# A change to a kernel

A Trainium2 kernel in Tile. Each change is traced through the code before it is run; then its result is given, and at the end why.

## The inputs

From the reference program:

~~~python
D_MODEL = 1024
BATCH = 1
SEQ = 256
DEPTH = 2
MEM_LEN = 256
HEAD_DIM = D_MODEL // 16
H_NA = 6
H_DIL = 6
H_MEM = 4
W_NA = H_NA * HEAD_DIM
W_DIL = H_DIL * HEAD_DIM
W_MEM = H_MEM * HEAD_DIM
MIX_WIDTH = W_NA + W_DIL + W_MEM
IN_WIDTH = 3 * W_NA + 3 * W_DIL + W_MEM
GRID_W = 64
NA_KH = 8
NA_KW = 16
NA_QROWS = 2
RPB_H = 2 * NA_KH - 1
RPB_W = 2 * NA_KW - 1
DIL_CFG = ((128, 1), (512, 4), (2048, 16))
DIL_QBLOCK = 128
ROPE_THETA = 10000.0
D_FF = 2816
N_EXPERTS = 8
TOP_K = 2
D_FF_EXPERT = 3584
MOE_BLOCK = 256
N_DENSE = (DEPTH + 1) // 2
N_MOE = DEPTH // 2
RMS_EPS = 1e-6
NEG_INF = -1e30
kernel_name = "hybrid_na_dilated_mem_moe_encoder"
_drawn_inputs = setup_inputs
def setup_inputs(seed: int = 0) -> dict:
    key = jax.random.key(seed)
    ks = jax.random.split(key, 24)
    f32 = jnp.float32
    def nrm(k, shape, scale):
        return jax.random.normal(k, shape, f32) * scale
    def gain(k, shape):
        return 1.0 + 0.05 * jax.random.normal(k, shape, f32)
    return {
        "x": nrm(ks[0], (BATCH, SEQ, D_MODEL), 1.0),
        "mem": nrm(ks[1], (BATCH, MEM_LEN, D_MODEL), 1.0),
        "g_attn": gain(ks[2], (DEPTH, D_MODEL)),
        "w_in": nrm(ks[3], (DEPTH, D_MODEL, IN_WIDTH), D_MODEL ** -0.5),
        "g_qk_na": gain(ks[4], (DEPTH, 2, HEAD_DIM)),
        "rpb_na": nrm(ks[5], (DEPTH, H_NA, RPB_H, RPB_W), 0.1),
        "g_qk_dil": gain(ks[6], (DEPTH, 2, HEAD_DIM)),
        "g_mem": gain(ks[7], (DEPTH, D_MODEL)),
        "w_mem_kv": nrm(ks[8], (DEPTH, D_MODEL, 2 * W_MEM), D_MODEL ** -0.5),
        "g_qk_mem": gain(ks[9], (DEPTH, 2, HEAD_DIM)),
        "g_out": gain(ks[10], (DEPTH, MIX_WIDTH)),
        "w_out": nrm(ks[11], (DEPTH, MIX_WIDTH, D_MODEL), MIX_WIDTH ** -0.5),
        "g_ffn": gain(ks[12], (DEPTH, D_MODEL)),
        "w_gate_dense": nrm(ks[13], (N_DENSE, D_MODEL, D_FF), D_MODEL ** -0.5),
        "w_up_dense": nrm(ks[14], (N_DENSE, D_MODEL, D_FF), D_MODEL ** -0.5),
        "w_down_dense": nrm(ks[15], (N_DENSE, D_FF, D_MODEL), D_FF ** -0.5),
        "w_router": nrm(ks[16], (N_MOE, D_MODEL, N_EXPERTS), D_MODEL ** -0.5),
        "w_gate_moe": nrm(ks[17], (N_MOE, N_EXPERTS, D_MODEL, D_FF_EXPERT), D_MODEL ** -0.5),
        "w_up_moe": nrm(ks[18], (N_MOE, N_EXPERTS, D_MODEL, D_FF_EXPERT), D_MODEL ** -0.5),
        "w_down_moe": nrm(ks[19], (N_MOE, N_EXPERTS, D_FF_EXPERT, D_MODEL), D_FF_EXPERT ** -0.5),
    }
def setup_inputs(seed=0):
    import zlib
    import numpy as np
    out = dict(_drawn_inputs(seed))
    spreads = {}
    factors = {}
    for name, (base, spread) in spreads.items():
        noise = np.random.default_rng([zlib.crc32(name.encode()), seed]).standard_normal(out[name].shape)
        drawn = base * np.exp(spread * noise) if base else spread * noise
        out[name] = __import__('jax').numpy.asarray(drawn.astype(out[name].dtype))
    for name, factor in factors.items():
        out[name] = (out[name] * factor).astype(out[name].dtype)
    return out
~~~

## The kernel

This version passes the check below. Parts that the changes do not touch are left out, as marked.

~~~python
import math
from contextlib import ExitStack
import concourse.bass as bass
import concourse.tile as tile
from concourse import mybir
from concourse._compat import with_exitstack
F32 = mybir.dt.float32
F32R = mybir.dt.float32r
BF16 = mybir.dt.bfloat16
I32 = mybir.dt.int32
AF = mybir.ActivationFunctionType
ALU = mybir.AluOpType
AX = mybir.AxisListType
D = 1024
T = 256
KT = D // 128
NT = T // 128
HD = 64
H_NA, H_DIL, H_MEM = 6, 6, 4
W_NA, W_DIL, W_MEM = H_NA * HD, H_DIL * HD, H_MEM * HD
GRID_W = 64
ROWS = T // GRID_W
NA_KH, NA_KW = 8, 16
RPB_H, RPB_W = 2 * NA_KH - 1, 2 * NA_KW - 1
DFF = 2816
NE = 8
DFE = 3584
EPS = 1e-6
CAP = 128
NEG = -1e30
C_ID, C_MADD, C_ROPE, C_LNC = 0, 128, 192, 448
C_IOTA = C_LNC + 2 * T
C_LT, C_NUM, C_ROWS, C_TRI, C_END = C_IOTA + 128, C_IOTA + 192, C_IOTA + 200, C_IOTA + 206, C_IOTA + 334
@with_exitstack
def encoder_kernel(ctx: ExitStack, tc: tile.TileContext, a: dict, consts: bass.AP, out: bass.AP):
    nc = tc.nc
    PSUM = bass.MemoryType.PSUM
    SPL, AHEAD = 3, 2
    const = ctx.enter_context(tc.tile_pool(name="const", bufs=1, reuse_waits="tile"))
    h = const.tile([128, NT, D], F32, name="h")
    cs = const.tile([128, 128], F32, name="cs")
    ones = const.tile([128, 1], F32, name="ones")
    gt = const.tile([128, 72], F32, name="gt")
    gq8 = const.tile([128, 8], F32, name="gq8")
# ... lines 45 to 47 left out
    G_ATTN, G_MEM, G_OUT, G_FFN, G_NA, G_QM = 0, 16, 32, 48, 64, 68
    groups = []
    raws = [const.tile([128, 2048], F32, name=f"raw{i}") for i in range(3)]
    his = [const.tile([128, 2048], F32R, name=f"whi{i}", tag=f"whi{i}") for i in range(SPL)]
    los = [const.tile([128, 2048], F32R, name=f"wlo{i}", tag=f"wlo{i}") for i in range(SPL)]
    slots, sent = [], [None]
    raw, spl, whole, free, once = {}, {}, list(raws), [], []
    pos_ = {"dma": 0, "split": 0, "use": 0, "end": 1 << 30, "most": 1 << 30}
    def wmat(ap, c0, n, kk=4):
        v = ap.rearrange("(k p) n -> p k n", p=128)
        return [v[:, i:i + kk, c0:c0 + n] for i in range(0, KT, kk)]
    def wrows(ap, k0, k1):
        v = ap.rearrange("(k p) n -> p k n", p=128)
        return [v[:, i:min(i + 2, k1), :] for i in range(k0, k1, 2)]
    def shaped(t, g):
        return t[:, :g.shape[1] * g.shape[2]].rearrange("p (a b) -> p a b", a=g.shape[1])
    def load(dst, src):
        with tc.issue_after(sent[0]) if sent and sent[0] else ExitStack():
            dma = nc.sync.dma_start(dst, src)
        if sent:
            sent[0] = dma.ins
    def halves(t):
        return [t[:, :1024], t[:, 1024:]]
# ... lines 71 to 84 left out
    def issue_split(engine=None):
        i = pos_["split"]
        t = raw.pop(i)
        g = groups[i]
        slot = (his[i % SPL], los[i % SPL]) if i < n_dense else slots[(i - n_dense) % len(slots)]
        hi, lo = (shaped(x, g) for x in slot)
        pieces = 2 if i < n_dense else 1
        w = g.shape[1] * g.shape[2] // pieces
        for c in range(pieces):
            x, xh, xl = (v[:, c * w:(c + 1) * w] for v in (t, *slot))
            nc.scalar.activation(xh, x, AF.Copy)
            (engine or nc.vector).tensor_tensor(xl, x, xh.bitcast(F32), op=ALU.subtract)
        spl[i] = (hi, lo)
        pos_["split"] += 1
        if any(t is x for x in once) and pos_["dma"] + len(free) >= n_dense + ONCE:
            pass
        elif i < pos_["end"]:
            (whole if i < n_dense else free).append(t)
            fill()
        else:
            raw[i] = t
    def next_group(ahead=None):
        i = pos_["use"]
        if ahead is None:
            ahead = AHEAD if i < n_dense else len(slots) - 1
        while pos_["split"] < min(len(groups), i + 1 + ahead, pos_["most"]):
            issue_split()
        pos_["use"] += 1
        return spl.pop(i)
    def more_raw(tag):
        if tag == "u":
            t = const.tile([128, 4096], F32, name="rawu", tag="u")
            whole.extend([t[:, :2048], t[:, 2048:]])
        else:
            whole.extend(const.tile([128, 2048], F32, name=f"raw{tag}{i}", tag=f"{tag}{i}") for i in range(2))
        fill()
    def released(i):
        free.append(raw.pop(i))
        fill()
    O_DIL, O_MEM = 3 * W_NA, 3 * W_NA + 3 * W_DIL
# ... lines 125 to 160 left out
    NCH = DFE // 512
    groups += expert_groups(0, list(range(NCH)))
    def mm3(ps, xs, ws, start, stop):
        (xh, xl), (wh, wl) = xs, ws
        nc.tensor.matmul(ps, xh, wh, start=start, stop=False)
        nc.tensor.matmul(ps, xh, wl, start=False, stop=False)
        return nc.tensor.matmul(ps, xl, wh, start=False, stop=stop).ins
    def rsqrt(pool, dst, src, scale, n):
        shape = [128] + (n if isinstance(n, list) else [n])
        xv, y, t = (pool.tile(shape, F32, name=f"rs_{v}{math.prod(shape)}", tag=f"rs_{v}", bufs=2) for v in "xyt")
        E = nc.vector
        E.tensor_scalar(xv, src, scale, EPS, op0=ALU.mult, op1=ALU.add)
        E.tensor_scalar(y.bitcast(I32), xv.bitcast(I32), -0.5, float(0x5F3759DF), op0=ALU.mult, op1=ALU.add)
        for i in range(3):
            E.tensor_tensor(t, y, y, op=ALU.mult)
            E.scalar_tensor_tensor(t, t, -0.5, xv, op0=ALU.mult, op1=ALU.mult)
            E.scalar_tensor_tensor(dst if i == 2 else y, t, 1.5, y, op0=ALU.add, op1=ALU.mult)
    def row_rstd(pool, dst, src):
        ss = pool.tile([128, NT, 2], F32, name="ss", bufs=2)
        for part in range(4):
            last = square(pool.tile([128, D // 2], F32, name="junk"), ss, src, part)
        rstd_of(pool, dst, ss)
        return last
    def square(junk, ss, src, part):
        q, t = divmod(part, NT)
        return nc.scalar.activation(junk, src[:, t, q * 512:q * 512 + 512], AF.Square, accum_out=ss[:, t, q:q + 1]).ins
    def rstd_of(pool, dst, ss):
        nc.vector.tensor_tensor(ss[:, :, 0], ss[:, :, 0], ss[:, :, 1], op=ALU.add)
        rsqrt(pool, dst, ss[:, :, 0], 1.0 / D, NT)
    def gcol(base, l, k):
        return gt[:, base + 8 * l + k:base + 8 * l + k + 1]
    def dense():
        st = ExitStack()
        with st:
            dp = st.enter_context(tc.tile_pool(name="dense", bufs=1))
            psum = st.enter_context(tc.tile_pool(name="densep", bufs=1, space=PSUM))
            cd = dp.tile([128, C_IOTA - C_MADD], F32, name="cd")
            mh1 = const.tile([128, KT, T], F32R, name="mh1", tag="m0")
            ml1 = const.tile([128, KT, T], F32R, name="ml1", tag="m1")
            vm = [dp.tile([128, NT, W_MEM], F32, name=f"vm{l}") for l in range(2)]
            kmT = [dp.tile([128, 2, T], F32, name=f"kmT{l}") for l in range(2)]
            rs_m = dp.tile([128, NT], F32, name="rs_m")
# ... lines 203 to 207 left out
            warm = dp.tile([128, 1], F32, name="warm")
            nc.scalar.activation(warm, ones, AF.Exp)
            def bank(tag, bufs):
                return psum.tile([128, 512], F32, name=tag, tag=tag, bufs=bufs)
            def acc():
                return bank("acc", 3)
            def sbank():
                return bank("s", 2)
            def tr():
                return bank("tr", 2)
            def transposed(src, dst_h, dst_l, gbase, l):
                for k in range(KT):
                    pt = (sbank if k % 2 else tr)()
                    for t in range(NT):
                        nc.tensor.transpose(pt[:, t * 128:(t + 1) * 128], src[:, t, k * 128:(k + 1) * 128], ident)
                    g = gcol(gbase, l, k)
                    last = nc.scalar.activation(dst_h[:, k, :], pt[:, :T], AF.Copy, scale=g)
                    nc.vector.scalar_tensor_tensor(dst_l[:, k, :], pt[:, :T], g, dst_h[:, k, :].bitcast(F32),
                                                   op0=ALU.mult, op1=ALU.subtract)
                return tc.issue_after(last.ins)
# ... lines 228 to 241 left out
            def head_norm(pool, src, n, between=None):
                v = src.rearrange("p t (h d) -> p t h d", d=HD)
                sq = pool.tile([128, NT, 6, HD], F32, name="hn_sq", tag="hn", bufs=2)[:, :, :n]
                ss = pool.tile([128, NT, 6], F32, name="hn_ss", bufs=2)[:, :, :n]
                rs = pool.tile([128, NT, 6], F32, name="hn_rs", bufs=2)[:, :, :n]
                nc.scalar.activation(sq, v, AF.Square)
                nc.vector.reduce_sum(ss, sq, axis=AX.X)
                rsqrt(pool, rs, ss, 1.0 / HD, [NT, n])
                if between:
                    between()
                nc.vector.tensor_tensor(v, v, rs[:, :, :, None].to_broadcast([128, NT, n, HD]), op=ALU.mult)
            def to_heads(dst, src, c0, scale):
                pt = tr()
                for t in range(NT):
                    nc.tensor.transpose(pt[:, t * 128:(t + 1) * 128], src[:, t, c0:c0 + 128], ident)
                if scale is None:
                    nc.scalar.activation(dst, pt[:, :T], AF.Copy)
                else:
                    nc.scalar.activation(dst, pt[:, :T], AF.Copy, scale=scale)
            def halves_of_heads(pool, src, c0, scale, n):
# ... lines 262 to 264 left out
                if n is None:
                    hi, lo = (pool.tile([128, T], F32R, name=f"q{i}", bufs=2) for i in "hl")
                else:
                    both = pool.tile([128, 2, T], F32R, name="kk", tag=n)
# ... lines 269 to 277 left out
            def mem_keys(pool, l, xh, xl):
                km = pool.tile([128, NT, W_MEM], F32, name="km", tag="q_mem")
                def done(t, ps):
                    nc.scalar.activation(km[:, t, :], ps[:, :W_MEM], AF.Copy, scale=rs_m[:, t:t + 1])
                project(xh, xl, W_MEM, done)
                head_norm(pool, km, H_MEM)
                return km
            def mem_turn(l, km):
                for j in range(2):
                    to_heads(kmT[l][:, j, :], km, j * 128, gt[:, G_QM + 2 * l + 1:G_QM + 2 * l + 2])
            def mem_values(l, xh, xl):
                def done(t, ps):
                    nc.scalar.activation(vm[l][:, t, :], ps[:, :W_MEM], AF.Copy, scale=rs_m[:, t:t + 1])
                return project(xh, xl, W_MEM, done)
            def attention_layer(l):
                with ExitStack() as sa:
                    ap = sa.enter_context(tc.tile_pool(name=f"attn{l}", bufs=1, reuse_waits="tile"))
                    wk = ap
                    u = const.tile([128, KT, 2, T], F32R, name="u", tag="u")
                    uh, ul = u[:, :, 0, :], u[:, :, 1, :]
                    qk_dil = ap.tile([128, NT, 2 * W_DIL], F32, name="qk_dil")
                    qk_na = ap.tile([128, NT, 2 * W_NA], F32, name="qk_na")
                    v_dil = ap.tile([128, NT, W_DIL], F32, name="v_dil")
                    v_na = ap.tile([128, NT, W_NA], F32, name="v_na")
                    qmT = ap.tile([128, 2, T], F32, name="qmT")
                    rope = ap.tile([128, 2, NT, 2, HD], F32, name="rope")
                    gdil = ap.tile([128, 2, HD], F32, name="gdil")
                    rs_u = ap.tile([128, NT], F32, name="rs_u")
                    if l == 0:
                        mt = ap.tile([128, NT, D], F32, name="mt", tag="bias")
                        mh = ap.tile([128, KT, T], F32R, name="mh", tag="oh")
                        ml = ap.tile([128, KT, T], F32R, name="ml", tag="ol")
                        grow = ap.tile([72, 128], F32, name="grow", tag="sq", bufs=3)
# ... lines 311 to 332 left out
                    win = [ap.tile([128, H_NA // 2, span], F32, name=f"win{i}", tag=f"win{i}") for i in range(2)]
# ... lines 334 to 350 left out
                    bias = ap.tile([128, H_NA, 2 + ROWS, GRID_W], F32, name="bias", tag="bias")
# ... lines 352 to 361 left out
                    oh = ap.tile([128, KT, T], F32R, name="oh", tag="oh")
                    ol = ap.tile([128, KT, T], F32R, name="ol", tag="ol")
                    rs_o = ap.tile([128, 3, NT], F32, name="rs_o")
                    sqs = {}
                    def pair(j, q, k, scales=(None, None)):
                        return [halves_of_heads(wk, src, c0 + j * 128, sc, n)
                                for src, c0, sc, n in ((*q, scales[0], None), (*k, scales[1], f"win{j % 2}"))]
                    def attend(grp, pr, qT, kT, v, biases):
                        po, pTs = bank("o", 1), []
                        for j in range(2):
# ... lines 372 to 380 left out
                            mn = wk.tile([128, NT], F32, name="mn", bufs=4)
                            ls = wk.tile([128, NT], F32, name="ls", bufs=4)
                            p = wk.tile([128, NT, T], F32, name="p", bufs=3)
# ... lines 384 to 406 left out
                            pT = wk.tile([128, NT, T], F32, name="pT", bufs=2)
# ... lines 408 to 415 left out
                        sq = wk.tile([128, T], F32, name="sq", tag="sq", bufs=3)
# ... lines 417 to 424 left out
                    def group_rstd(grp, width):
                        pss = bank("o", 1)
                        for t in range(NT):
                            nc.tensor.matmul(pss[:, t:t + 1], sqs[grp][:, t * 128:(t + 1) * 128], ones,
                                             start=True, stop=True)
                        rsqrt(wk, rs_o[:, grp, :], pss[:, :NT], 1.0 / width, NT)
# ... lines 431 to 446 left out
                    def cols(dst, c0, n):
                        def done(t, ps):
                            nc.scalar.activation(dst[:, t, c0:c0 + n], ps[:, :n], AF.Copy, scale=rs_u[:, t:t + 1])
                        project(uh, ul, n, done)
                    def na_bias(hd):
                        return [bias[:, hd, 2 - 2 * t:2 - 2 * t + ROWS].rearrange("p a b -> p (a b)")
                                for t in range(NT)]
                    def dil_bias(hd):
                        return [lnc[:, t, :] for t in range(NT)]
                    for s in range(2):
                        cols(qk_dil, s * W_DIL, W_DIL)
                        x = qk_dil.rearrange("p t (s h d) -> p t s h d", s=2, d=HD)[:, :, s]
                        def turned():
                            t1 = wk.tile([128, NT, H_DIL, HD], F32, name="rp1", tag="hn", bufs=2)
                            rb = [rope[:, s, :, i, None, :].to_broadcast([128, NT, H_DIL, HD]) for i in range(2)]
                            nc.gpsimd.tensor_tensor(t1, x, rb[1], op=ALU.mult)
                            nc.vector.tensor_tensor(x, x, rb[0], op=ALU.mult)
                            hf = HD // 2
                            nc.vector.tensor_tensor(x[..., :hf], x[..., :hf], t1[..., hf:], op=ALU.add)
                            nc.vector.tensor_tensor(x[..., hf:], x[..., hf:], t1[..., :hf], op=ALU.add)
# ... lines 467 to 478 left out
                    q_mem = ap.tile([128, NT, W_MEM], F32, name="q_mem", tag="q_mem")
# ... lines 480 to 503 left out
            def dense_ffn():
                with ExitStack() as sf:
                    fp = sf.enter_context(tc.tile_pool(name="ffn", bufs=1, reuse_waits="tile"))
                    NF = DFF // 128
                    u = const.tile([128, KT, 2, T], F32R, name="u", tag="u")
                    uh, ul = u[:, :, 0, :], u[:, :, 1, :]
                    rs = fp.tile([128, NT], F32, name="rs")
# ... lines 511 to 513 left out
                    hTh = fp.tile([128, NF, T], F32R, name="hTh", tag="hTh")
                    hTl = fp.tile([128, NF, T], F32R, name="hTl", tag="hTl")
                    rsb = fp.tile([128, T], F32, name="rsb")
                    def turned_project(name):
                        wh, wl = next_group()
                        b = fp.tile([128, 2, T], F32, name="b", bufs=2)
                        d = fp.tile([128, 2, T], F32, name=name, bufs=2)
# ... lines 521 to 529 left out
                    rows = fp.tile([128, NT, 128], F32, name="rows")
# ... lines 531 to 533 left out
                    def gated(sg):
                        nc.vector.tensor_tensor(sg, sg, rb, op=ALU.mult)
                        nc.scalar.activation(sg, sg, AF.Silu)
                        nc.gpsimd.tensor_tensor(sg, sg, rb, op=ALU.mult)
# ... lines 538 to 572 left out
    def moe():
        with ExitStack() as st:
            mp = st.enter_context(tc.tile_pool(name="moe", bufs=1, reuse_waits="tile"))
            psum = st.enter_context(tc.tile_pool(name="moep", bufs=1, space=PSUM, reuse_waits="tile"))
            for i in range(RAW_MOE):
                whole.append(mp.tile([128, 2048], F32, name=f"rawm{i}"))
# ... lines 579 to 583 left out
            slots.append(halves(const.tile([128, 2048], F32R, name="wlast", tag=f"whi{b}")))
            def tr():
                return psum.tile([128, 512], F32, name="tr", bufs=2)
            def cb():
                return psum.tile([128, 512], F32, name="cb", bufs=2)
            ss = mp.tile([128, NT, 2], F32, name="ss")
            rs = mp.tile([128, NT], F32, name="rs")
            cm = mp.tile([128, C_TRI - C_IOTA], F32, name="cm")
            load(cm, consts[:, C_IOTA:C_TRI])
            tri = mp.tile([128, 128], F32, name="tri", tag="th", bufs=2)
            load(tri, consts[:, C_TRI:])
            hg = mp.tile([128, NT, D], F32, name="hg")
            gf = a["g_ffn"][1]
            load(hg[:, 1, :], bass.AP(tensor=gf.tensor, offset=gf.offset, ap=[[0, 128], [1, D]]))
            wr = mp.tile([128, KT, 32], F32, name="wr", tag="sg", bufs=2)
            padded = nc.gpsimd.memset(wr, 0.0)
            load(wr[:, :, :NE], a["w_router"][0].rearrange("(k p) e -> p k e", p=128))
            acc = mp.tile([128, 2048], F32, name="once")
            more = [mp.tile([128, 1024], F32, name="rawh"), *halves(acc)]
            once.extend(more[1:])
            phTs = [mp.tile([128, T], F32R, name=f"phT{i}") for i in range(3)]
            more += [mp.tile([128, 1024], F32, name="before", tag=v) for v in LATER]
# ... lines 606 to 612 left out
            whole.append(const.tile([128, 2048], F32, name="rawlast", tag=f"wlo{b}"))
            fill()
            junk = mp.tile([128, 512], F32, name="junk", tag="th", bufs=2)
# ... lines 616 to 621 left out
            hTs = [mp.tile([128, 4, T], F32, name=f"hT{i}", tag=f"x2{i}") for i in range(2)]
            more = psum.tile([128, 2, 512], F32, name="y", bufs=1)
# ... lines 624 to 635 left out
            pl = psum.tile([128, 512], F32, name="gu", bufs=2)
# ... lines 637 to 639 left out
            lgT = mp.tile([128, T], F32, name="lgT", tag="ph")
            def busy(ins, n, v=hTs[0][:, 0, :]):
                idle = psum.tile([128, 2, 512], F32, name="y", bufs=1)
                with tc.issue_after(ins):
                    for _ in range(n):
                        nc.tensor.matmul(idle[:, 0, :T], v[:, :128], v, start=True, stop=True)
# ... lines 646 to 649 left out
            lg = mp.tile([128, NT, NE], F32, name="lg")
# ... lines 651 to 655 left out
            first = mp.tile([128, NT, NE], F32, name="first")
            rank0 = mp.tile([128, NT], F32, name="rank0")
            selb0 = mp.tile([128, NT], BF16, name="selb0")
# ... lines 659 to 662 left out
            trib = mp.tile([128, 128], BF16, name="trib", tag="sg", bufs=2)
            oneb = mp.tile([128, 128], BF16, name="oneb", tag="tl", bufs=2)
            nc.vector.tensor_copy(trib, tri)
            nc.vector.memset(oneb, 1.0)
            def places(sel, n):
                pp = tr()
                nc.tensor.matmul(pp[:, 0:n], trib, sel[0], start=True, stop=True)
                nc.tensor.matmul(pp[:, n:2 * n], trib, sel[1], start=True, stop=False)
                nc.tensor.matmul(pp[:, n:2 * n], oneb, sel[0], start=False, stop=True)
                nc.tensor.matmul(pp[:, 2 * n:3 * n], oneb, sel[0], start=True, stop=False)
                return pp, nc.tensor.matmul(pp[:, 2 * n:3 * n], oneb, sel[1], start=False, stop=True)
            pp, placed = places([selb0[:, t:t + 1] for t in range(NT)], 1)
            busy(placed.ins, 1)
            pos0 = mp.tile([128, NT], F32, name="pos0")
            nc.vector.tensor_tensor(pos0, rank0, pp[:, :NT], op=ALU.add)
            regs = mp.tile([128, 2 * NE], I32, name="regs")
            nc.vector.tensor_copy(regs[:, 0:1], pp[:, NT:NT + 1])
            def places_of(i):
                return [mp.tile([128, KT, CAP], F32R, name=f"x{i}{j}", tag=f"x{i}{j}") for j in range(2)]
            xs = [places_of(0), None, places_of(2)]
            posS = mp.tile([128, NT, NE], F32, name="posS")
            gateS = mp.tile([128, NT, NE], F32, name="gateS")
            def one_hot(col, io, w=CAP):
                ph = mp.tile([128, NT, CAP], F32, name="ph", tag="ph")
                shape = [128, NT, CAP // w, w]
                nc.vector.tensor_tensor(ph.rearrange("p t (a b) -> p t a b", b=w),
                                        io[:, None, None, :w].to_broadcast(shape),
                                        (pos if col == 0 else posS)[:, :, col:col + 1, None].to_broadcast(shape),
                                        op=ALU.is_equal)
                return ph
            def turn_hot(ph, dst):
                pt = tr()
                for t in range(NT):
                    nc.tensor.transpose(pt[:, t * 128:(t + 1) * 128], ph[:, t, :], ident)
                nc.scalar.activation(dst, pt[:, :T], AF.Copy)
            def gather(col, first, slot, bank, between=None):
                io = cm[:, :128]
                if first:
                    io = mp.tile([128, 128], F32, name="io2", tag="eqm")
                    nc.vector.tensor_scalar(io, cm[:, :128], float(first), None, op0=ALU.add)
                at = pos0[:, :, None] if col == 0 else posS[:, :, col:col + 1]
                ph = mp.tile([128, NT, CAP], F32, name="ph", tag="ph")
# ... lines 705 to 723 left out
            m1 = mp.tile([128, NT], F32, name="m1")
            gtm = mp.tile([128, NT, NE, NE], F32, name="gtm")
            eqm = mp.tile([128, NT, NE, NE], F32, name="eqm")
            rank = mp.tile([128, NT, NE], F32, name="rank")
            sel = mp.tile([128, NT, NE], F32, name="sel")
            selb = mp.tile([128, NT, NE], BF16, name="selb")
# ... lines 730 to 732 left out
            def choices(ins):
                with tc.issue_after(ins):
                    nc.vector.tensor_tensor(gtm, lj, li, op=ALU.is_gt)
                    nc.vector.tensor_tensor(eqm, lj, li, op=ALU.is_equal)
                    nc.vector.tensor_tensor(eqm, eqm, lt[:, None].to_broadcast([128, NT, NE, NE]), op=ALU.mult)
                    nc.vector.tensor_tensor(gtm, gtm, eqm, op=ALU.add)
                    nc.vector.reduce_sum(rank, gtm, axis=AX.X)
                    nc.vector.tensor_scalar(selb, rank, 1.5, None, op0=ALU.is_lt)
                    nc.vector.tensor_scalar(sel, rank, 1.5, None, op0=ALU.is_lt)
                    nc.vector.reduce_max(m1, lg, axis=AX.X)
                return places([selb[:, t, :] for t in range(NT)], NE)[0]
            pp = gather(0, 0, 0, cb, choices)
            pos = mp.tile([128, NT, NE], F32, name="pos")
            nc.vector.scalar_tensor_tensor(pos.rearrange("p t e -> p (t e)"), sel.rearrange("p t e -> p (t e)"),
                                           -1024.0, pp[:, :2 * NE], op0=ALU.mult, op1=ALU.add)
            cnt = mp.tile([128, NE], F32, name="cnt")
            nc.vector.tensor_copy(cnt, pp[:, 2 * NE:3 * NE])
            gate = mp.tile([128, NT, NE], F32, name="gate")
            gs = mp.tile([128, NT], F32, name="gs")
            nc.vector.tensor_tensor(gate, lg, m1[:, :, None].to_broadcast([128, NT, NE]), op=ALU.subtract)
            for t in range(NT):
                last = nc.scalar.activation(gate[:, t, :], gate[:, t, :], AF.Exp, scale=rs[:, t:t + 1])
            with tc.issue_after(last.ins):
                nc.scalar.activation(m1[:, 0:1], ones, AF.Silu)
            nc.vector.tensor_tensor(gate, gate, sel, op=ALU.mult)
            nc.vector.reduce_sum(gs, gate, axis=AX.X)
            nc.vector.reciprocal(gs, gs)
            nc.vector.tensor_tensor(gate, gate, gs[:, :, None].to_broadcast([128, NT, NE]), op=ALU.mult)
            parts = []
            def spare(slot):
                return [v.rearrange("p k c -> p (k c)").rearrange("p (q n) -> p q n", q=2) for v in xs[slot]]
            def take(y, to=parts):
                yh, yl = to
                for q in range(2):
                    nc.scalar.activation(yh[:, q, :], y[q], AF.Copy)
                for q in range(2):
                    nc.vector.tensor_tensor(yl[:, q, :], y[q], yh[:, q, :].bitcast(F32), op=ALU.subtract)
            def combine(col, slot, bank, of=parts):
                yh, yl = of
                for q in range(2):
                    for t in range(NT):
                        pc = bank()
                        ts = slice(t * 128, t * 128 + 128)
                        pq = phTs[slot][:, ts]
                        nc.tensor.matmul(pc, pq, yh[:, q, :], start=True, stop=False)
                        nc.tensor.matmul(pc, pq, yl[:, q, :], start=False, stop=True)
                        hv = h[:, t, q * 512:q * 512 + 512]
                        nc.vector.scalar_tensor_tensor(hv, pc, gateS[:, t, col:col + 1], hv, op0=ALU.mult, op1=ALU.add)
            ov = out.rearrange("b (t p) d -> p (b t) d", p=128)
            ends = []
            def finish(c, y, ins):
                v = mp.tile([128, 256], F32, name="zc", tag=f"x{c // 2 * 2}{c % 2}")
                nc.scalar.activation(v, y, AF.Copy)
                ends.append((c, v))
                with tc.issue_after(ins):
                    if c:
                        store(*ends.pop(0))
                    if c == 3:
                        store(*ends.pop(0))
            def store(c, v):
                col, slot = plan[-1][0][:2]
                for t in range(NT):
                    pv = (tr if c % 2 else cb)()[:, :256]
                    nc.tensor.matmul(pv, phTs[slot][:, t * 128:t * 128 + 128].bitcast(F32), v, start=True, stop=True)
                    hv = h[:, t, c * 256:c * 256 + 256]
                    nc.vector.scalar_tensor_tensor(hv, pv, gateS[:, t, col:col + 1], hv, op0=ALU.mult, op1=ALU.add)
                    nc.sync.dma_start(ov[:, t, c * 256:c * 256 + 256], hv)
            yacc = [once[i].rearrange("p (q n) -> p q n", q=2) for i in range(2)]
            def segment(seg, mode, before, after):
                pos_["end"] = pos_["use"] + 12 * len(seg[2])
                if isinstance(mode, int):
                    small_segment(seg, mode, before, after)
                else:
                    for i in range(pos_["use"], pos_["split"]):
                        if i in raw:
                            released(i)
                    split_segment(seg, mode, before, after)
                while pos_["split"] < min(len(groups), pos_["end"] + len(slots) - 1):
                    issue_split()
                assert pos_["use"] == pos_["end"]
            def small_segment(seg, w, before, after):
                col, slot, chunks, _ = seg
                ng = 128 // w
                n = 1024 // ng
                xr = mp.tile([128, KT, 64], F32, name="xr", tag="tl", bufs=2)[:, :, :w]
                for q in range(2):
                    ks = slice(q * 4, q * 4 + 4)
                    nc.gpsimd.tensor_tensor(xr[:, ks, :], xs[slot][0][:, ks, :w].bitcast(F32),
                                            xs[slot][1][:, ks, :w].bitcast(F32), op=ALU.add)
                last_of_all = seg is plan[-1][0]
                rows = [cm[:, 198 + ng + j:199 + ng + j] for j in range(ng)]
                y = psum.tile([128, 2, 512], F32, name="y", bufs=1)[:, 0, :n]
                for i in range(pos_["use"], pos_["split"]):
                    spl.pop(i)
                def take_raw(many):
                    i = pos_["use"]
                    pos_["use"] += many
                    return list(range(i, i + many)), [shaped(raw[j], groups[j]) for j in range(i, i + many)]
                def gate_up(warm):
                    ps = psum.tile([128, 512], F32, name="gu", bufs=2)[:, :n]
                    for ks in ([0, 1], [2, 3], [4, 5], [6, 7]) if paired[col] else ([0, 1, 2, 3, 4, 5, 6, 7],):
                        taken, v = take_raw(len(ks))
                        half = len(ks) // 2
                        for k in ks:
                            for j in range(ng):
                                m, c0 = j * n // 512, j * n % 512
                                done = nc.tensor.matmul(ps[j * w:j * w + w, :], xr[:, k, :],
                                                 v[m * half + (k - ks[0]) // 2][:, k % 2, c0:c0 + n],
                                                 start=k == 0, stop=k == KT - 1)
                            if k % 2 and len(ks) == KT:
                                released(taken.pop(0))
                        for i in taken:
                            released(i)
                        if warm and ks[-1] < KT - 1:
                            busy(done.ins, 2, hg[:, 0, :T])
                    t = mp.tile([128, 512], F32, name="sg", bufs=2)[:, :n]
                    nc.scalar.copy(t, ps)
                    return t
                def turn(t):
                    nf = n // 128
                    pt = tr().rearrange("p (f c) -> p f c", f=4)[:, :nf, :]
                    for f in range(nf):
                        nc.tensor.transpose(pt[:, f, :], t[:, f * 128:(f + 1) * 128], ident)
                    s = mp.tile([128, 4, 64], F32, name="hs", tag="th", bufs=2)[:, :nf, :]
                    nc.scalar.activation(s, pt[:, :, :64], AF.Silu)
                    nc.vector.tensor_tensor(s, pt[:, :, 64:], s, op=ALU.mult)
                    return [s[:, f % nf, f // nf * w:f // nf * w + w] for f in range(4)]
                def down_columns(s):
                    for c in range(4):
                        taken, v = take_raw(1)
                        z = psum.tile([128, 512], F32, name="gu", bufs=2)[:, :256]
                        for f in range(4):
                            j = f % ng * w
                            last = nc.tensor.matmul(z[j:j + w, :], s[f], v[0][:, f, :], start=f < ng, stop=f >= 4 - ng)
                        released(taken[0])
                        finish(c, z, last.ins)
                def take_parts():
                    hi, lo = ([v.rearrange("p q c -> p (q c)")[:, j * n:j * n + n] for j in range(ng)] for v in parts)
                    for j in range(ng):
                        nc.scalar.activation(hi[j], y, AF.Copy, scale=rows[j])
                    for j in range(ng):
                        nc.vector.scalar_tensor_tensor(lo[j], y, rows[j], hi[j].bitcast(F32), op0=ALU.mult,
                                                       op1=ALU.subtract)
                def down(s, first, last):
                    for f in range(4):
                        taken, v = take_raw(1)
                        for j in range(ng):
                            nc.tensor.matmul(y[j * w:j * w + w, :], s[f], v[0][:, 0, j * n:j * n + n],
                                             start=first and f == 0, stop=last and f == 3)
                        released(taken[0])
# ... lines 883 to 907 left out
            def result():
                y = psum.tile([128, 2, 512], F32, name="y", bufs=1)
                return [y[:, q, :] for q in range(2)]
            def split_segment(seg, mode, before, after):
# ... lines 912 to 914 left out
                tiles = [slot, other] if mode == "two" else [slot]
# ... lines 916 to 921 left out
                def turn(hc):
                    pt = tr().rearrange("p (f c) -> p f c", f=4)
                    for f in range(4):
                        nc.tensor.transpose(pt[:, f, :], hc[:, f * 128:(f + 1) * 128], ident)
                    th = mp.tile([128, 4, 128], F32R, name="th", bufs=2)
                    tl = mp.tile([128, 4, 128], F32R, name="tl", bufs=2)
                    nc.scalar.activation(th, pt, AF.Copy)
                    nc.vector.tensor_tensor(tl, pt, th.bitcast(F32), op=ALU.subtract)
                    return th, tl
                def gate_up():
                    hcs = [mp.tile([128, 512], F32, name="sg", bufs=2) for _ in tiles]
                    ps = {}
                    def part(m, kg, i, w):
                        if i == 0 and kg == 0:
                            ps[m] = [psum.tile([128, 512], F32, name="gu", bufs=2) for _ in tiles]
                        x = xs[tiles[i]]
                        for k in range(2):
                            kk = kg * 2 + k
                            mm3(ps[m][i], (x[0][:, kk, :], x[1][:, kk, :]), (w[0][:, k, :], w[1][:, k, :]),
                                kk == 0, kk == KT - 1)
                        if kg == 3 and m == 0:
                            nc.scalar.activation(hcs[i], ps[m][i], AF.Silu)
                        elif kg == 3:
                            nc.vector.tensor_tensor(hcs[i], ps[m][i], hcs[i], op=ALU.mult)
# ... lines 946 to 961 left out
                def down(ths, first, last):
                    for f in range(4):
                        wh, wl = next_group()
                        for i, (th, tl) in enumerate(ths):
                            for q in range(2):
                                sl = slice(q * 512, q * 512 + 512)
                                mm3(y[i][q], (th[:, f, :], tl[:, f, :]), (wh[:, 0, sl], wl[:, 0, sl]),
                                    first and f == 0, last and f == 3)
# ... lines 970 to 989 left out
                if last_of_all:
                    for c in range(4):
                        wh, wl = next_group()
                        zc = psum.tile([128, 512], F32, name="gu", bufs=2)[:, :256]
# ... lines 994 to 997 left out
                    return
                down(ths, len(chunks) == 1, True)
                for i in reversed(range(len(tiles))):
                    v = y[i]
                    if col == 1:
                        for q in range(2):
                            if chunks[0] == 0:
                                nc.vector.tensor_copy(yacc[i][:, q, :], y[i][q])
                            else:
                                nc.vector.tensor_tensor(yacc[i][:, q, :], y[i][q], yacc[i][:, q, :], op=ALU.add)
                        v = [yacc[i][:, q, :] for q in range(2)]
                    if i and col != 1:
                        take(v, spare(slot))
                        combine(col, other, bank, spare(slot))
                    elif final and not i and col:
                        take(v)
                if final and col == 1 and mode == "one":
                    nc.vector.memset(yacc[1], 0.0)
            n0 = nc.values_load(regs[0:1, 0:1], min_val=0, max_val=T)
            paired = {c: c >= 4 for c in range(NE)}
            pos_["most"] = 1 << 30
            while pos_["split"] < pos_["use"] + len(slots) - 1:
                issue_split()
            nc.vector.memset(cnt[:, 0:1], 4.0 * T)
            num = cm[:, 192:200]
            rk = mp.tile([128, NE], F32, name="rk")
            perm = mp.tile([128, NE, NE], F32, name="perm", tag="sg", bufs=2)
            srt = mp.tile([128, NT, NE, NE], F32, name="srt", tag="gtm")
            tie = mp.tile([128, NE, NE], F32, name="tie", tag="eqm")
# ... lines 1027 to 1030 left out
            nc.vector.tensor_tensor(tie, tie, lt, op=ALU.mult)
            nc.vector.tensor_tensor(perm, perm, tie, op=ALU.add)
            nc.vector.reduce_sum(rk, perm, axis=AX.X)
            nc.vector.tensor_tensor(perm, num[:, :, None].to_broadcast([128, NE, NE]),
                                    rk[:, None, :].to_broadcast([128, NE, NE]), op=ALU.is_equal)
            for i, v in enumerate((num, cnt)):
                nc.vector.tensor_tensor(tie, perm, v[:, None, :].to_broadcast([128, NE, NE]), op=ALU.mult)
                nc.vector.reduce_sum(rk, tie, axis=AX.X)
                nc.vector.tensor_copy(regs[:, 1 + 7 * i:8 + 7 * i], rk[:, 1:])
            for dst, v in ((posS, pos), (gateS, gate)):
                nc.vector.tensor_tensor(srt, perm[:, None].to_broadcast([128, NT, NE, NE]),
                                        v[:, :, None, :].to_broadcast([128, NT, NE, NE]), op=ALU.mult)
                nc.vector.reduce_sum(dst, srt, axis=AX.X)
            every = list(range(NCH))
            ids = nc.values_load_multi_w_load_instructions(regs[0:1, 1:8], engines=[mybir.EngineType.SP],
                                                           min_val=0, max_val=NE - 1)[1]
            n_tok = nc.values_load_multi_w_load_instructions(regs[0:1, 8:15], min_val=0, max_val=T)[1]
            head, tail = every[:4], every[4:]
            plan = [((0, 0, every, True), [(2, 0, 2)]),
                    ((2, 2, every, True), [(7, 0, 1)]),
                    ((7, 1, head, True), [(1, 0, 0), (1, CAP, 2)]),
                    ((1, 0, [0], False), []),
                    ((7, 1, tail, True), [(6, 0, 1)]),
                    ((1, 0, [1], False), []),
                    ((6, 1, head, True), []),
                    ((1, 0, [2], False), []),
                    ((6, 1, tail, True), [(5, 0, 1)]),
                    ((1, 0, [3], False), []),
                    ((5, 1, head, True), []),
                    ((1, 0, [4], False), []),
                    ((5, 1, tail, True), [(3, 0, 1)]),
                    ((1, 0, [5], False), []),
                    ((3, 1, every, True), [(4, 0, 1)]),
                    ((1, 0, [6], True), []),
                    ((4, 1, every, True), [])]
            for seg, _ in plan[1:]:
                groups.extend(expert_groups(ids[seg[0] - 1], seg[2], paired[seg[0]], seg is plan[-1][0]))
            before = []
            def states():
                return [dict(raw), dict(spl), list(free), dict(pos_)]
            sent.clear()
            for seg, after in plan:
                saved, left = states(), []
                def arm(mode):
                    for d, v in zip((raw, spl, free, pos_), saved):
                        d.clear()
                        d.extend(v) if isinstance(d, list) else d.update(v)
                    segment(seg, mode, before if seg[3] else [], after)
                    left.append([[(k, id(v)) for k, v in sorted(raw.items())], sorted(spl), [id(v) for v in free],
                                 dict(pos_)])
                col = seg[0]
                n = n_tok[col - 1] if col else n0
                modes = [("two", CAP), ("one", 64), (64, 32), (32, 0)][0 if col < 4 else 1:2 if col < 3 else 4]
                def choose(modes):
                    if len(modes) == 1:
                        return arm(modes[0][0])
                    with tc.If(n > modes[0][1]) as br:
                        arm(modes[0][0])
                    with br.Else():
                        choose(modes[1:])
                if col == 0:
                    first_y = result()
                choose(modes)
                if col == 0:
                    xs[1] = places_of(1)
                    parts.extend(mp.tile([128, 2, 512], F32R, name=v, tag=v) for v in ("yh", "yl"))
                    take(first_y)
                assert all(x == left[0] for x in left), left
                if seg[3]:
                    before = [(*seg[:2], None)] + ([(1, 2, [yacc[1][:, q, :] for q in range(2)])] if col == 1 else [])
    RAW_MOE = 3
    ONCE = 72
    LATER = ["yh", "yl", "x10", "x11"]
    pos_["most"] = n_dense
    dense()
    moe()
_INS = ["x", "mem", "g_attn", "w_in", "g_qk_na", "rpb_na", "g_qk_dil", "g_mem", "w_mem_kv", "g_qk_mem",
        "g_out", "w_out", "g_ffn", "w_gate_dense", "w_up_dense", "w_down_dense", "w_router",
        "w_gate_moe", "w_up_moe", "w_down_moe"]
def _constants():
    import numpy as np
    c = np.zeros((128, C_END), np.float32)
    p = np.arange(128)
# ... lines 1114 to 1118 left out
    col = p % GRID_W
# ... lines 1120 to 1139 left out
def kernel(**inputs):
    import numpy as _np
    import concourse.bacc as _bacc
    import concourse.tile as _tile
    from concourse import mybir as _mybir
# ... lines 1145 to 1147 left out
    for name in _INS:
# ... lines 1149 to 1151 left out
        args[name] = nc.dram_tensor(f"in_{name}_dram", x.shape, _mybir.dt.from_np(x.dtype), kind="ExternalInput").ap()
    cat = [_np.asarray(inputs[nm]).reshape(16, 128) for nm in ("g_attn", "g_mem", "g_out", "g_ffn")]
    for nm in ("g_qk_na", "g_qk_mem"):
        cat.append(_np.tile(_np.asarray(inputs[nm]).reshape(4, HD), (1, 2)))
    arrays["gains_dram"] = _np.ascontiguousarray(_np.concatenate(cat))
    args["gains"] = nc.dram_tensor("gains_dram", (72, 128), F32, kind="ExternalInput").ap()
    arrays["consts_dram"] = _constants()
    consts = nc.dram_tensor("consts_dram", (128, C_END), F32, kind="ExternalInput").ap()
    out = nc.dram_tensor("out_dram", (1, T, D), F32, kind="ExternalOutput").ap()
# ... lines 1161 to 1165 left out
~~~

## The check

Each version is built for the chip and then run in the instruction-level simulator with its race detector on. The run must end, and the outputs must be finite and agree with the reference within bounds. A version can fail by a data race, a semaphore race, a deadlock, NaN or inf, wrong values, a read of memory that it has not written, or a refusal by the build. The simulator fills memory that was never written with NaN and refuses most reads of bytes that still belong to an earlier tile. Tile gives a tile its slot at its first write; tiles of one tag take their slots in the order in which the code first writes them, while other ready work may be reordered; a deadlock over slots is found when the kernel is built.

## Change 1, to the kernel above

~~~diff
--- before.py
+++ after.py
@@ -781,7 +781,7 @@
             ov = out.rearrange("b (t p) d -> p (b t) d", p=128)
             ends = []
             def finish(c, y, ins):
-                v = mp.tile([128, 256], F32, name="zc", tag=f"x{c // 2 * 2}{c % 2}")
+                v = once[c // 2][:, c % 2 * 256:c % 2 * 256 + 256]
                 nc.scalar.activation(v, y, AF.Copy)
                 ends.append((c, v))
                 with tc.issue_after(ins):
@@ -798,7 +798,7 @@
                     nc.vector.scalar_tensor_tensor(hv, pv, gateS[:, t, col:col + 1], hv, op0=ALU.mult, op1=ALU.add)
                     nc.sync.dma_start(ov[:, t, c * 256:c * 256 + 256], hv)
             yacc = [once[i].rearrange("p (q n) -> p q n", q=2) for i in range(2)]
-            def segment(seg, mode, before, after):
+            def segment(seg, mode, before, after, ahead=True):
                 pos_["end"] = pos_["use"] + 12 * len(seg[2])
                 if isinstance(mode, int):
                     small_segment(seg, mode, before, after)
@@ -807,7 +807,7 @@
                         if i in raw:
                             released(i)
                     split_segment(seg, mode, before, after)
-                while pos_["split"] < min(len(groups), pos_["end"] + len(slots) - 1):
+                while ahead and pos_["split"] < min(len(groups), pos_["end"] + len(slots) - 1):
                     issue_split()
                 assert pos_["use"] == pos_["end"]
             def small_segment(seg, w, before, after):
@@ -1037,6 +1037,7 @@
                 nc.vector.tensor_tensor(tie, perm, v[:, None, :].to_broadcast([128, NE, NE]), op=ALU.mult)
                 nc.vector.reduce_sum(rk, tie, axis=AX.X)
                 nc.vector.tensor_copy(regs[:, 1 + 7 * i:8 + 7 * i], rk[:, 1:])
+            nc.vector.scalar_tensor_tensor(regs[:, 15:16], rk[:, 2:3], 32.0 - CAP, rk[:, 3:4], op0=ALU.add, op1=ALU.max)
             for dst, v in ((posS, pos), (gateS, gate)):
                 nc.vector.tensor_tensor(srt, perm[:, None].to_broadcast([128, NT, NE, NE]),
                                         v[:, :, None, :].to_broadcast([128, NT, NE, NE]), op=ALU.mult)
@@ -1044,7 +1045,7 @@
             every = list(range(NCH))
             ids = nc.values_load_multi_w_load_instructions(regs[0:1, 1:8], engines=[mybir.EngineType.SP],
                                                            min_val=0, max_val=NE - 1)[1]
-            n_tok = nc.values_load_multi_w_load_instructions(regs[0:1, 8:15], min_val=0, max_val=T)[1]
+            *n_tok, few = nc.values_load_multi_w_load_instructions(regs[0:1, 8:16], min_val=0, max_val=T)[1]
             head, tail = every[:4], every[4:]
             plan = [((0, 0, every, True), [(2, 0, 2)]),
                     ((2, 2, every, True), [(7, 0, 1)]),
@@ -1068,13 +1069,14 @@
             before = []
             def states():
                 return [dict(raw), dict(spl), list(free), dict(pos_)]
-            sent.clear()
-            for seg, after in plan:
+            def restore(saved):
+                for d, v in zip((raw, spl, free, pos_), saved):
+                    d.clear()
+                    d.extend(v) if isinstance(d, list) else d.update(v)
+            def any_counts(seg, after):
                 saved, left = states(), []
                 def arm(mode):
-                    for d, v in zip((raw, spl, free, pos_), saved):
-                        d.clear()
-                        d.extend(v) if isinstance(d, list) else d.update(v)
+                    restore(saved)
                     segment(seg, mode, before if seg[3] else [], after)
                     left.append([[(k, id(v)) for k, v in sorted(raw.items())], sorted(spl), [id(v) for v in free],
                                  dict(pos_)])
@@ -1088,16 +1090,33 @@
                         arm(modes[0][0])
                     with br.Else():
                         choose(modes[1:])
-                if col == 0:
-                    first_y = result()
                 choose(modes)
-                if col == 0:
-                    xs[1] = places_of(1)
-                    parts.extend(mp.tile([128, 2, 512], F32R, name=v, tag=v) for v in ("yh", "yl"))
-                    take(first_y)
                 assert all(x == left[0] for x in left), left
+            def added_next(seg):
                 if seg[3]:
-                    before = [(*seg[:2], None)] + ([(1, 2, [yacc[1][:, q, :] for q in range(2)])] if col == 1 else [])
+                    before[:] = [(*seg[:2], None)]
+                    if seg[0] == 1:
+                        before.append((1, 2, [yacc[1][:, q, :] for q in range(2)]))
+            sent.clear()
+            first_y = result()
+            any_counts(*plan[0])
+            xs[1] = places_of(1)
+            parts.extend(mp.tile([128, 2, 512], F32R, name=v, tag=v) for v in ("yh", "yl"))
+            take(first_y)
+            added_next(plan[0][0])
+            then = states(), list(before)
+            with tc.If(few > 32) as br:
+                for seg, after in plan[1:]:
+                    any_counts(seg, after)
+                    added_next(seg)
+            with br.Else():
+                restore(then[0])
+                before[:] = then[1]
+                modes = ["two" if seg[0] == 1 else "one" if seg[0] == 2 else 32 for seg, _ in plan]
+                for i, (seg, after) in enumerate(plan[1:], 1):
+                    small_next = i + 1 < len(plan) and isinstance(modes[i + 1], int)
+                    segment(seg, modes[i], before if seg[3] else [], after, not small_next)
+                    added_next(seg)
     RAW_MOE = 3
     ONCE = 72
     LATER = ["yh", "yl", "x10", "x11"]
~~~

### Trace

1. The diff, hunk by hunk.
- `finish`: `v` is no longer a new `zc` tile in tags `x00`, `x01`, `x20`, `x21`. It is a 256-column slice of `once[c // 2]`, a half of `acc` (tile "once", [128, 2048] F32).
- `segment` gains `ahead`, which gates the trailing `issue_split` loop.
- A new VectorE `scalar_tensor_tensor` writes `regs[:, 15:16]` from `rk[:, 2:3]` and `rk[:, 3:4]`.
- The register load widens from `regs[0:1, 8:15]` to `8:16` and yields `few`.
- `restore`, `any_counts` and `added_next` are split out of the old loop, and `before` is now changed in place.
- `plan[0]` runs first. `plan[1:]` is then traced twice: under `tc.If(few > 32)` with the nested choices, and under `Else` with fixed modes.

2. The new `regs` write. `regs` is [128, 16] I32. Column 0 holds n0, columns 1..7 the ids and 8..14 the counts, so column 15 is in bounds and was unused. After the `i = 1` trip, `rk` holds the counts in rank order and nothing rewrites it before the new instruction. An I32 output from F32 inputs on VectorE is legal for SBUF, and both inputs start at partition 0. Its VectorE neighbours are the `tensor_copy` into `regs[:, 8:15]` and the `srt` multiply, and Tile tracks `rk` and `regs` as operands. Column 15 is written before the load that reads it.

3. The range of `few`. The value is `max(rk[2] + 32 - 128, rk[3])`. Since `rk[3] >= 0`, it lies in 0..256 and matches `min_val=0, max_val=T`. `few <= 32` means rank 2 has at most 128 tokens and rank 3 at most 32. `n_tok[col - 1]` still indexes seven values.

4. Are the `Else` modes valid for those counts? The slice `[0 if col < 4 else 1 : 2 if col < 3 else 4]` makes "one" available to col 2 and 32 available to cols 3..7. `modes[0][1]` pairs "two" with `n > CAP` and runs col 1 as "two" or "one". Forcing "two" for col 1 covers up to 256 places. The counts are ranked in descending order, with `cnt[:, 0:1]` set to `4.0 * T` to pin expert 0 at rank 0. Ranks 4..7 are therefore at most rank 3, at most 32. The modes fit.

5. Which arm runs? 256 tokens times top-2 gives 512 selections over 8 experts, about 64 each. For `rk[3] <= 32`, ranks 3..7 would hold at most 160 of the 512. With router weights of scale `D_MODEL ** -0.5` on normalised rows, that imbalance is unlikely. The `If` arm very probably runs, and the `Else` arm has only to build.

6. The `Else` bookkeeping. `modes[i]` is indexed by plan position: i = 1 is col 2 with "one", i = 2 is col 7 with 32, and i = 3 is col 1 with "two". `small_next` is true for i = 1, so there is no trailing split. In `small_segment`, `spl.pop(i)` covers `range(use, split)`, and `take_raw` reads `raw[j]`. `issue_split` keeps `raw[i] = t` for `i >= pos_["end"]`, so groups that `next_group` pre-splits past the end keep their raw tile. For i = 2, `ahead` is true. The loop condition is `pos_["split"] < end + len(slots) - 1`, and it starts from `pos_["split"]`. Whether the small segment moves `pos_["split"]` up to `end` is decided in left-out lines 883 to 907. With two small segments in a row there is no such case in this plan, because cols 7, 6, 5, 3 and 4 each follow a col-1 segment. For i = 16, `small_next` is false and `min(len(groups), ...)` bounds the loop. No printed line raises a KeyError.

7. Is `once` free when `finish` writes it? `yacc[i]` is `once[i]` viewed as [128, 2, 512]. Segment 15, `(1, 0, [6], True)`, is the last col-1 segment. For `i = 0` and `final`, `take(v)` copies `yacc[0]` into `parts` inside that segment, so `yacc[0]` is consumed. `yacc[1]` is not taken there. `added_next` puts `(1, 2, [yacc[1][:, q, :] ...])` into `before`, which segment 16 consumes in left-out lines (883 to 907, 970 to 989).

8. The `finish` slices for c = 0..3 are `once[0][:, 0:256]`, `once[0][:, 256:512]`, `once[1][:, 0:256]` and `once[1][:, 256:512]`. They are disjoint and inside 1024 columns. c = 2 and c = 3 overwrite `yacc[1][:, 0, :]`. Is that before its read? `finish` is called from `down_columns` and from the `if last_of_all:` block, which ends in `return`. So the handling of `before` is traced ahead of it or alongside it. The old `zc` took tags `x20`/`x21`, the tiles `spare(2)` uses. The order is not printed, but the printed `return` places the split path's `finish` last. Tile orders the write after earlier-traced reads of the same tile.

9. Is `once` still a raw DMA buffer then? `issue_split` stops recycling it with `if any(t is x for x in once) and pos_["dma"] + len(free) >= n_dense + ONCE: pass`. `ONCE = 72` lies within the first expert's 84 groups (`12 * 7`), before the branch. In that `pass` case `raw[i]` is not kept, and it happens long before segment 16. No DMA lands there late.

10. The pipeline in `finish`. For c = 0, `v0` is copied. c = 1 stores v0, c = 2 stores v1, and c = 3 stores v2 and v3. Each slice is written once by ScalarE and read by two matmuls. The moving operand `v` is F32 and the stationary one is bitcast to F32, the same dtypes as before. `ends` is empty after each trace, so the second tracing starts clean.

11. Tiles across the outer branch. `xs`, `parts`, `phTs` and `yacc` are made before `tc.If`, so both arms name the same tiles. Removing `zc` also removes an in-branch reallocation of the `x..` tags. That reallocation would have released `xs` tiles which the `Else` arm still uses. Whether `gather` (lines 705 to 723 left out) allocates into `xs` inside a branch is not printed. The `If` arm now nests up to four `tc.If` levels around whole sequences of segments. The Trainium skill does not say whether a depth or register limit applies. The removed loop carried no hand-written waits, and `sent.clear()` still precedes `plan[0]`.

12. Space. Four `zc` tiles go and no tile is added, so SBUF does not grow. The PSUM tags `tr`, `cb`, `y` and `gu` are unchanged.

13. Weighing. No printed line gives a certain fault. The `If` arm repeats the old sequence with `finish` redirected. The riskiest new access is the ScalarE write into `once[1]` at c = 2. It is closed by `finish` sitting in the `last_of_all` block that ends in `return`, after the `before` list has handed `yacc[1]` to segment 16. The remaining risks are a build refusal or slot deadlock from the doubled, nested trace, and a bookkeeping error in the `Else` arm. The forecast is a pass.

Verdict before the run: it passes the check (chance of passing: 62 in 100).

### Result

The version passed the check. It also gave the right result on a Trainium2 chip.

## Why change 1 passed

A near version deadlocked:

~~~text
DeadlockException: Deadlock detected!
Tile zc_22727 (needed by I-21851, BassTileConditionalBlock from kernel.py::1089) is waiting for a slot of tag 'x00' of pool 'moe' (bufs=1); all of that tag's slots are held by x00_4870.
If the tiles on a line above must be live at the same time, raise bufs= for their tag or give some of them another tag.
  line 1180, in kernel: with _tile.TileContext(nc) as tc:
~~~

From that version to this one:

~~~diff
--- before.py
+++ after.py
@@ -782,5 +782,5 @@
             ends = []
             def finish(c, y, ins):
-                v = mp.tile([128, 256], F32, name="zc", tag=f"x{c // 2 * 2}{c % 2}")
+                v = once[c // 2][:, c % 2 * 256:c % 2 * 256 + 256]
                 nc.scalar.activation(v, y, AF.Copy)
                 ends.append((c, v))
~~~

The weakest place is where `finish` puts `v`. The change wraps `plan[1:]` in `tc.If(few > 32)` and its `Else`, while `xs = [places_of(0), None, places_of(2)]` is allocated before that block in tags `x00`, `x01`, `x20`, `x21` of pool `moe` (`bufs=1`). Both arms go on using those tiles.

The near version kept `mp.tile(..., name="zc", tag=f"x{c // 2 * 2}{c % 2}")`, so c = 0 asks for tag `x00`. The message states the rule: `zc_22727`, needed by the conditional block I-21851, waits for the one slot of `x00`, held by `x00_4870`. `x00_4870` is written before the outer `tc.If(few > 32)`, and the col-1 segments inside it read `xs[0]` in `x = xs[tiles[i]]`, so `x00_4870` keeps its slot until that `If` ends, and the last segment's own `If` inside it (line 1089), the block that needs `zc`, finds none. In the original kernel each segment had its own branch, and the last one, `((4, 1, every, True), [])`, has slot 1 with nothing to gather. That likely left slots 0 and 2 released before `zc` was needed; whether that last segment touches them elsewhere is in left-out lines.

`v = once[c // 2][:, c % 2 * 256:c % 2 * 256 + 256]` allocates nothing. It takes four disjoint 256-column slices of `acc`, made before the branch. Its new risk is overwriting `yacc[1]` at c = 2 and 3. That write comes at the end of the last segment, and the simulator and chip runs gave right values.

The trace in hindsight. Step 11 decided it: removing `zc` removes an in-branch reallocation of the `x..` tags. The near version shows that such a reallocation does not release the `xs` tile, as the step puts it, but waits for its slot, which is a build-time deadlock.

Step 11's "up to four `tc.If` levels" holds: the slice `[0:4]` for col 3 holds four modes, giving three `If`s, and the outer one makes four. Step 6 is false where it says that cols 7, 6, 5, 3 and 4 each follow a col-1 segment: the first col-7 segment, `((7, 1, head, True), ...)`, follows the col-2 segment. Its conclusion stands, since col 2 runs as "one" and no two small segments are adjacent.

Steps 6, 8 and 9 rested on left-out lines. The result settles the build, nesting and `yacc[1]` doubts for this input. Which arm ran is not shown.

To carry over. When a change wraps several segments in one `tc.If`, list every tile allocated inside it by tag and check that no tile made before the block, and still used inside it, holds that tag's only slot. Where a slice of an older tile replaces the allocation, check that its last reader is traced first.
